# A change to a kernel

A Trainium2 kernel in Tile. Each change is traced through the code before it is run; then its result is given, and at the end why.

## The inputs

From the reference program:

~~~python
D_MODEL = 1024
BATCH = 1
SEQ = 512
DEPTH = 1
CTX_LEN = 256
GRID_W = 64
N_BRANCHES = 2
EPS = 1e-6
F32 = jnp.float32
DN_HEADS = 8
DN_DK = 128
DN_DV = 128
DN_CONV = 5
DN_CHUNK = 64
MLA_HEADS = 8
MLA_Q_RANK = 384
MLA_KV_RANK = 256
MLA_NOPE = 128
MLA_ROPE = 64
MLA_QK_DIM = MLA_NOPE + MLA_ROPE
MLA_V = 128
Q_BLOCK = 128
ROPE_BASE = 10000.0
N_EXPERTS = 16
EC_CAPACITY = 2
EXPERT_FF = 1408
DN_QKV_DIM = 2 * DN_HEADS * DN_DK + DN_HEADS * DN_DV
OFF_Z = DN_QKV_DIM
OFF_ALPHA = OFF_Z + DN_HEADS * DN_DV
OFF_BETA = OFF_ALPHA + 2 * DN_HEADS
OFF_CQ = OFF_BETA + 2 * DN_HEADS
OFF_CKV = OFF_CQ + MLA_Q_RANK
OFF_KROPE = OFF_CKV + MLA_KV_RANK
OFF_GATE = OFF_KROPE + MLA_ROPE
D_IN = OFF_GATE + N_BRANCHES * D_MODEL
IN_OFFSETS = (OFF_Z, OFF_ALPHA, OFF_BETA, OFF_CQ, OFF_CKV, OFF_KROPE, OFF_GATE)
kernel_name = "hybrid_deltanet_mla_ec_moe_dit_block"
_drawn_inputs = setup_inputs
def setup_inputs(seed: int = 0) -> dict:
    key = jax.random.key(seed)
    ks = jax.random.split(key, 26)
    d = D_MODEL
    nrm = lambda k, shape, scale: jax.random.normal(k, shape, F32) * scale
    gain = lambda k, n: 1.0 + 0.02 * jax.random.normal(k, (DEPTH, n), F32)
    dt = jnp.exp(jax.random.uniform(ks[10], (DEPTH, 2, DN_HEADS), F32, math.log(1e-3), math.log(1e-1)))
    return {
        'x': nrm(ks[0], (BATCH, SEQ, d), 1.0),
        'c': nrm(ks[1], (BATCH, d), 1.0),
        'ctx': nrm(ks[2], (BATCH, CTX_LEN, d), 1.0),
        'c_ctx': nrm(ks[3], (d,), 1.0),
        'ada_w': nrm(ks[4], (DEPTH, d, 6 * d), d ** -0.5),
        'ada_b': nrm(ks[5], (DEPTH, 6 * d), 0.02),
        'norm1_g': gain(ks[6], d),
        'norm2_g': gain(ks[7], d),
        'w_in': nrm(ks[8], (DEPTH, d, D_IN), d ** -0.5),
        'conv_w': nrm(ks[9], (DEPTH, DN_CONV, DN_QKV_DIM), DN_CONV ** -0.5),
        'a_log': jnp.log(jax.random.uniform(ks[11], (DEPTH, 2, DN_HEADS), F32, 1.0, 16.0)),
        'dt_bias': dt + jnp.log(-jnp.expm1(-dt)),
        'dn_norm_g': gain(ks[12], DN_DV),
        'w_out_a': nrm(ks[13], (DEPTH, DN_HEADS * DN_DV, d), (DN_HEADS * DN_DV) ** -0.5),
        'q_a_norm_g': gain(ks[14], MLA_Q_RANK),
        'w_uq': nrm(ks[15], (DEPTH, MLA_Q_RANK, MLA_HEADS * MLA_QK_DIM), MLA_Q_RANK ** -0.5),
        'kv_a_norm_g': gain(ks[16], MLA_KV_RANK),
        'w_ukv': nrm(ks[17], (DEPTH, MLA_KV_RANK, MLA_HEADS * (MLA_NOPE + MLA_V)), MLA_KV_RANK ** -0.5),
        'q_norm_g': gain(ks[18], MLA_QK_DIM),
        'k_norm_g': gain(ks[19], MLA_QK_DIM),
        'w_out_b': nrm(ks[20], (DEPTH, MLA_HEADS * MLA_V, d), (MLA_HEADS * MLA_V) ** -0.5),
        'w_o': nrm(ks[21], (DEPTH, d, d), d ** -0.5),
        'router_w': nrm(ks[22], (DEPTH, d, N_EXPERTS), d ** -0.5),
        'w_gate': nrm(ks[23], (DEPTH, N_EXPERTS, d, EXPERT_FF), d ** -0.5),
        'w_up': nrm(ks[24], (DEPTH, N_EXPERTS, d, EXPERT_FF), d ** -0.5),
        'w_down': nrm(ks[25], (DEPTH, N_EXPERTS, EXPERT_FF, d), EXPERT_FF ** -0.5),
    }
def setup_inputs(seed=0):
    import zlib
    import numpy as np
    out = dict(_drawn_inputs(seed))
    spreads = {}
    factors = {'norm1_g': 3.512,
     'norm2_g': 2.926,
     'dn_norm_g': 4.648,
     'q_a_norm_g': 8.0,
     'kv_a_norm_g': 8.0,
     'q_norm_g': 8.0,
     'k_norm_g': 8.0}
    for name, (base, spread) in spreads.items():
        noise = np.random.default_rng([zlib.crc32(name.encode()), seed]).standard_normal(out[name].shape)
        drawn = base * np.exp(spread * noise) if base else spread * noise
        out[name] = jnp.asarray(drawn.astype(out[name].dtype))
    for name, factor in factors.items():
        out[name] = (out[name] * factor).astype(out[name].dtype)
    return out
~~~

## The kernel

This version passes the check below. Parts that the changes do not touch are left out, as marked.

~~~python
import math
from contextlib import ExitStack
from itertools import chain
import numpy as np
import concourse.bass as bass
import concourse.tile as tile
from concourse import mybir
from concourse._compat import with_exitstack
F32 = mybir.dt.float32
F32R = mybir.dt.float32r
BF16 = mybir.dt.bfloat16
AF = mybir.ActivationFunctionType
OP = mybir.AluOpType
AX = mybir.AxisListType
PSUM = bass.MemoryType.PSUM
DRAM = bass.MemoryType.DRAM
P = 128
D = 1024
KT = 8
SEQ = 512
CTX = 256
TOK = SEQ + CTX
NH = 8
EPS = 1e-6
RANK_Q = 384
RANK_KV = 256
ROPE = 64
QKD = 192
NE = 16
CAP = 64
FF = 1408
C_Q, C_K, C_V, C_Z, C_AL, C_CQ, C_CKV, C_KR, C_GT = 0, 1024, 2048, 3072, 4096, 4128, 4512, 4768, 4832
PRM = dict(yh=2, ne=2, me=7, eb=5, xl=4, zr=3.5, ring=(3, 1, 2, 6, 7, 8, 0, 4, 5), d3=3, ma=1, s3=1, r3=1.5, p0=40, h0=41, jc=100, c1=5, c2=1, ql=7, ql2=1, xe='ddap', p2=1, pin=7, qb=1, sl=0, wb=2, da=3, rb=3, mf=0, wv=1, yl=14, ai=4, am=130, ph=112, pp=113, va=110, sc=120, ld=1.22, la=1.0, lm=1.44, cm=1.03, stop=0, seed=None, gc=(0, 0, 4, 16, 16), ch=3, hp=0, rk=20, rz=30, rc=40, rg=25, ra=45, aa=2, lat=1.0, zp=1, gpre=1, ahead=6, rgate=10)
STEP_F = [4, 5, 0, 1, 2, 3]
STEP_B = [5, 4, 3, 2, 1, 0]
_COLS = {}
def _const_array():
    p = np.arange(P)[:, None]
    f = np.arange(P)[None, :]
    parts = [
        ("ident", (p == f)),
        ("nh", np.full((P, 1), -0.5)),
        ("half", np.full((P, 1), 0.5)),
# ... lines 44 to 69 left out
CONST = _const_array()
class _Job:
    def __init__(self, gen, after, lock):
        self.gen, self.after, self.need, self.guard = gen, list(after), lock, None
        self.done, self.ready, self.holds = False, 0.0, False
class _Emit:
    def __init__(self):
        self.jobs, self.clock, self.owner = [], 0.0, None
    def add(self, rank, gen, after=(), lock=False):
        j = _Job(gen, after, lock)
        j.rank = rank
        self.jobs.append(j)
        self.jobs.sort(key=lambda x: x.rank)
        return j
# ... lines 84 to 114 left out
    def until(self, *jobs):
        while any(not j.done for j in jobs):
            self.step()
def mm3(nc, out, wh, wl, xh, xl, first, last):
    nc.tensor.matmul(out, wh, xh, start=first, stop=False)
    nc.tensor.matmul(out, wh, xl, start=False, stop=False)
    nc.tensor.matmul(out, wl, xh, start=False, stop=last)
class _Pinned:
    def __init__(self, tc, engine):
        self._tc, self._e = tc, engine
    def __getattr__(self, name):
        f = getattr(self._e, name)
        return lambda *a, **kw: self._tc.keep_in_program_order(f(*a, **kw))
class _Together:
    def __init__(self, tc, engine):
        self._tc, self._e, self._first = tc, engine, True
    def __getattr__(self, name):
        f = getattr(self._e, name)
        def call(*a, **kw):
            if self._first:
                self._first = False
                return f(*a, **kw)
            with self._tc.high_priority():
                return self._tc.keep_in_program_order(f(*a, **kw))
        return call
@with_exitstack
def hybrid_block(ctx: ExitStack, tc: tile.TileContext, I, out, dbg=None):
    nc = tc.nc
    dbg = dbg or {}
    def tap(name, ap):
        if name in dbg:
            nc.sync.dma_start(dbg[name], ap)
    def opened(**kw):
        cm = tc.tile_pool(bufs=1, **kw)
        return cm.__enter__(), lambda: cm.__exit__(None, None, None)
    def kept(**kw):
        return ctx.enter_context(tc.tile_pool(bufs=1, **kw))
    LATE = dict(reuse_waits="tile")
    NCST = _COLS["cos"][0]
    cp = kept(name="cp")
    ce, ce_close = opened(name="ce")
    sm_cm = tc.tile_pool(name="sm", bufs=2)
    sm = sm_cm.__enter__()
    dr = kept(name="dr", space=DRAM)
    st_cm = tc.tile_pool(name="st", bufs=2)
    st = st_cm.__enter__()
    ps, ps_close = opened(name="ps", space=PSUM)
    psd, psd_close = opened(name="psd", space=PSUM)
    hq, hq_close = opened(name="hq", side="right", **LATE)
    hp, hp_close = opened(name="hp", side="right")
    def pmm(shape, name):
        return ps.tile(shape, F32, tag="mm", name=name, bufs=2)
    flip = [0]
    def ptr(shape, name):
        flip[0] ^= 1
        return ps.tile(shape, F32, tag=f"t{flip[0]}", name=name)
    def pdn(shape, name):
        return psd.tile(shape, F32, tag="dn", name=name, bufs=4)
    CUT = [0, _COLS["half"][1], _COLS["iota"][1], NCST]
    csts = [pool.tile([P, b - a], F32, name=f"cst{i}") for i, (pool, a, b) in enumerate(zip((cp, cp, ce), CUT, CUT[1:]))]
    nc.sync.dma_start(csts[0], I["cst"][:, 0:CUT[1]])
    def K(n):
        a, b = _COLS[n]
        i = sum(a >= c for c in CUT[1:])
        return csts[i][:, a - CUT[i]:b - CUT[i]]
    ident = K("ident")
    ya_d = [dr.tile([2 * P, SEQ], F32, name=f"ya_d{p}") for p in range(4)]
    yb_d = [dr.tile([2 * P, SEQ], F32, name=f"yb_d{p}") for p in range(4)]
    ma_d = dr.tile([D, SEQ], F32, name="ma_d")
    cq_d = dr.tile([RANK_Q, SEQ], F32, name="cq_d")
    ckv_d = dr.tile([RANK_KV, TOK], F32, name="ckv_d")
    gt_d = dr.tile([2 * D, SEQ], F32, name="gt_d")
    mod_d = dr.tile([2, D], F32, name="mod_d")
    def rsqrt(out_ap, in_ap, scale):
        nc.gpsimd.tensor_scalar(out_ap, in_ap, scale, EPS, op0=OP.mult, op1=OP.add)
        nh = K("nh")
        for _ in range(len(out_ap.shape) - 2):
            nh = nh.unsqueeze(2)
        nc.gpsimd.tensor_tensor(out_ap, out_ap, nh.to_broadcast(list(out_ap.shape)), op=OP.pow)
    cl = ce.tile([P, KT, 32], F32, name="cl")
# ... lines 195 to 198 left out
    abw = gp.tile([P, KT, 96], F32, name="abw")
    alv = gp.tile([P, 2, 16], F32, name="alv")
    vw, vw_close = opened(name="vw")
    vr, vr_close = opened(name="vr")
    VR = vr.tile([P, 2, P], F32, name="VR")
    xn = []
    for t in range(6):
        xt = vw.tile([P, D], F32, name=f"xt{t}")
# ... lines 207 to 209 left out
    row = 0
    VOFF = {}
# ... lines 212 to 222 left out
    ss0 = vr.tile([P, 6], F32, name="ss0")
    junk0 = st.tile([P, D], BF16, tag="whi", name="junk0")
    XT = vr.tile([P, KT, TOK], F32, name="XT")
    VT = cp.tile([P, row], F32, name="VT")
    CW = ce.tile([P, 120], F32, name="CW")
    V = lambda n: VT[:, VOFF[n][0]:VOFF[n][1]]
    CWv = CW.rearrange("p (t f) -> p t f", t=5)
    mods = {}
    def ada(q, raw_tile, banks, ahead):
        raws, pa = [], []
        def load(n):
            for k in range(len(raws), min(KT, n)):
                raw = raw_tile(f"aw{q}_{k}")
                nc.sync.dma_start(raw, I["ada_w"][0, k * P:(k + 1) * P, q * D:(q + 1) * D])
                raws.append(raw)
        for k0 in (0, 4):
            load(k0 + ahead)
            yield 0, 8, None
            if not pa:
                pa = [banks([P, 512], f"pa{q}_{h}") for h in range(2)]
            run = _Together(tc, nc.tensor)
            for h in range(2):
                for g in (3, 2, 1, 0):
                    run.matmul(pa[h][32 * g:32 * g + 32, :], cl[:, k0 + g, :],
                                     raws[k0 + g][:, h * 512:(h + 1) * 512], start=(k0 == 0), stop=(k0 == 4))
            yield 1.7, 0, None
        m = raws[KT - 1]
        for h in range(2):
            nc.scalar.activation(m[:, h * 512:(h + 1) * 512], pa[h], AF.Copy)
        yield 0, 2, None
        r = cp.tile([P, KT, 2], F32, name=f"mod{q}")
        b0 = VOFF["ada_b"][0] + q * KT
        for k0 in (0, 4):
# ... lines 256 to 262 left out
        yield 0.9, 1, None if q in (2, 5) else "-"
        if q in (2, 5):
            pr = banks([KT, P], f"pr{q}")
            rc = ce.tile([P, KT], F32, name=f"rc{q}")
            nc.vector.tensor_copy(rc, r[:, :, 0])
            nc.tensor.transpose(pr, rc, ident)
            rr = ce.tile([KT, P], F32, name=f"rr{q}")
# ... lines 270 to 272 left out
    def load_split(src, kt, m, name, lo_eng=None, tiles=None):
        raw, wh, wl = tiles or (st.tile([P, kt, m], F32, tag="raw", name=f"raw_{name}", **RAW),
                                st.tile([P, kt, m], F32R, tag="whi", name=f"wh_{name}", **WB),
                                st.tile([P, kt, m], F32R, tag="wlo", name=f"wl_{name}", **WB))
        issued[name] = nc.sync.dma_start(raw, src).ins
        nc.scalar.activation(wh, raw, AF.Copy)
        (lo_eng or nc.gpsimd).tensor_sub(wl, raw, wh.bitcast(F32))
        return wh, wl
    em = _Emit()
    em.tc = tc
    NB = 4
    TE, SE, VE, GP = (_Pinned(tc, e) for e in (nc.tensor, nc.scalar, nc.vector, nc.gpsimd))
    HT = [hp.tile([P, 2, 2, 2, SEQ], F32R, tag=f"h{i}", name=f"ht{i}") for i in range(2)]
    HT = [HT[i // 2][:, i % 2] for i in range(NB)]
    HC = hq.tile([P, 3, 2, 2, CTX], F32R, tag="V", name="hc0")
    HC = [HC[:, i] for i in range(3)] + [hq.tile([P, 2, 2, CTX], F32R, tag="QN", name="hc1")]
    hx = lambda k, l: HT[k // 2][:, k % 2, l]
    hc = lambda k, l: HC[k // 2][:, k % 2, l]
    SEG = ((slice(0, 512), 0), (slice(512, TOK), 1))
    md = ce.tile([P, NB, 2, 2, 2], F32, name="md")
    gs1 = ce.tile([P, NB, 2, 2], F32, name="gs1")
    FIRST = (("k0", C_K), ("q0", C_Q), ("v0", C_V), ("k1", C_K + P))
    first = {}
    aq, raws = [], []
    def load_block(i):
        a = vr.tile([P, 2, KT, 2 * P], F32, tag="aq", name=f"aq{i}", bufs=3)
        for l in (1, 0):
            nc.sync.dma_start(a[:, l], I["ada_w"][0, :, l * D + i * 256:l * D + i * 256 + 256].rearrange("(k p) c -> p k c", p=P))
        aq.append(a)
    def load_first(j):
        nm, c0 = FIRST[j]
        raw = st.tile([P, KT, P], F32, tag="raw", name=f"raw_{nm}")
        nc.sync.dma_start(raw, w_in[:, :, c0:c0 + P])
        raws.append(raw)
    def split_first(j):
        nm, _ = FIRST[j]
        if j < 2:
            w = [st.tile([P, KT, P], F32R, tag=("whi", "wlo")[l], name=f"wf{j}{l}") for l in range(2)]
        else:
            w = [vw.tile([P, KT, P], F32R, tag=f"xt{2 * j - 2 + l}", name=f"wf{j}{l}") for l in range(2)]
        SE.activation(w[0], raws[j], AF.Copy)
        GP.tensor_sub(w[1], raws[j], w[0].bitcast(F32))
        first[nm] = (w, pdn([P, 512], f"pl_{nm}"))
    def vectors():
        pt = ptr([P, 2, P], "ptv")
        TE.transpose(pt[:, 0, :row], VR[:row, 0, :], ident[:row, :row])
        TE.transpose(pt[:, 1, :120], VR[:120, 1, :], ident[:120, :120])
        VE.tensor_copy(VT, pt[:, 0, :row])
        VE.tensor_copy(CW, pt[:, 1, :120])
        SE.activation(cl[:, :, 0:2].rearrange("p k m -> p m k"),
                      VT[:, 0:16].rearrange("p (m k) -> p m k", k=KT), AF.Silu)
    def norm(t):
        SE.activation(junk0, xn[t], AF.Square, accum_out=ss0[:, t:t + 1])
        rsqrt(ss0[:, t:t + 1], ss0[:, t:t + 1], 1.0 / D)
        VE.tensor_scalar(xn[t], xn[t], ss0[:, t:t + 1], None, op0=OP.mult)
    def tokens(k):
        pl = (pmm if k in (4, 5) else pdn)([P, 512], f"pl{k}")
        for t in range(4):
            TE.transpose(pl[:, t * P:(t + 1) * P], xn[t][:, k * P:(k + 1) * P], ident)
        if k < 4:
            VE.tensor_copy(XT[:, k, 0:512], pl)
        else:
            SE.activation(XT[:, k, 0:512], pl, AF.Copy)
    def tokens_ctx(k):
        pc = ptr([P, 256], f"pcx{k}")
        for t in range(2):
            TE.transpose(pc[:, t * P:(t + 1) * P], xn[4 + t][:, k * P:(k + 1) * P], ident)
        SE.activation(XT[:, k, 512:], pc, AF.Copy)
    def modulate(i):
        pa = pmm([P, 512], f"pa{i}")
# ... lines 343 to 347 left out
        m = vw.tile([P, 512], F32, tag="ms", name=f"ms{i}", bufs=2)
# ... lines 349 to 362 left out
        for sl, j in SEG:
            if j:
                yield
            for kk in range(2):
                k, h = 2 * i + kk, (HC if j else HT)[i][:, kk]
                if j == 0:
                    ys[kk] = vw.tile([P, TOK], F32, tag=f"xt{kk}", name=f"hm{k}")
# ... lines 370 to 377 left out
    def begin(i, *names):
        for nm in names:
            w, pl = first[nm]
            for q, l in ((0, 0), (0, 1), (1, 0)):
                for k in (2 * i, 2 * i + 1):
                    TE.matmul(pl, w[q][:, k], hx(k, l), start=(k + q + l == 0), stop=(k == KT - 1 and q == 1))
# ... lines 384 to 441 left out
    abh = st.tile([P, KT, 96], F32R, tag="whi", name="abh")
    abl = st.tile([P, KT, 96], F32R, tag="wlo", name="abl")
# ... lines 444 to 466 left out
    ab = st.tile([P, 6, 96], F32, name="ab", bufs=1)
    beta = st.tile(G3, F32, name="beta", bufs=1)
    gg = st.tile(G3, F32, name="gg", bufs=1)
    eg = st.tile(G3, F32, name="eg", bufs=1)
    neg = st.tile(G3, F32, name="neg", bufs=1)
    aT = st.tile(G3, F32, name="aT", bufs=1)
    dss = st.tile(G3, F32, name="dss", bufs=1)
    def gates():
        pl, pc = yield from proj(0, 96, "ab", True, (abh, abl))
        abT = gp.tile([96, TOK], F32, name="abT")
# ... lines 477 to 485 left out
        xg = gp.tile(G3, F32, name="xg")
        e = gp.tile(G3, F32, name="e")
        u = gp.tile(G3, F32, name="u")
        lnu = gp.tile(G3, F32, name="lnu")
# ... lines 490 to 498 left out
        z0 = gp.tile(G3, F32, name="z0")
# ... lines 500 to 515 left out
        dsc = gp.tile(G3, F32, name="dsc")
# ... lines 517 to 530 left out
    junk = st.tile([P, QKD], BF16, name="junk", bufs=1)
    def conv(pl, pc, ft, y, name):
        n_ = TOK if pc is not None else SEQ
        x = cx.tile([P, TOK], F32, tag="cx", name=f"cx_{name}", bufs=3)
# ... lines 535 to 545 left out
    def to_tokens(y, nt, name):
        for t0 in range(0, nt, 4):
            n = min(4, nt - t0)
            p_ = ptr([P, 4, P], f"ptn_{name}{t0}")
            for t in range(n):
                nc.tensor.transpose(p_[:, t], y[:, (t0 + t) * P:(t0 + t + 1) * P], ident)
            yield p_, t0, n
    def power(out_ap, in_ap, which):
        c = K(which)
        for _ in range(len(out_ap.shape) - 2):
            c = c.unsqueeze(2)
        nc.gpsimd.tensor_tensor(out_ap, in_ap, c.to_broadcast(list(out_ap.shape)), op=OP.pow)
    QK, QV, Z = {}, {}, {}
    NK, SK, RQ = {}, {}, {}
    def pair_tiles(p):
        if p in QK:
            return
        pool = dp if p % 2 else dq
        QK[p] = pool.tile([P, 2, 2, TOK], F32, tag="qk", name=f"qk{p}")
        QV[p] = pool.tile([P, 2, SEQ + TOK], F32, tag="qv", name=f"qv{p}")
        NK[p] = sm.tile([P, 6, 2], F32, tag="nk", name=f"nk{p}")
        SK[p] = sm.tile([P, 6, 2], F32, tag="sk", name=f"sk{p}")
        RQ[p] = sm.tile([P, 4, 2], F32, tag="rq_", name=f"rq_{p}")
# ... lines 569 to 597 left out
    def head_v(h):
        p, a = divmod(h, 2)
        pair_tiles(p)
        y = cx.tile([P, TOK], F32, tag="cy", name=f"cy{h}", bufs=1)
        pl, pc = yield from proj(C_V + h * P, P, f"v{h}", True)
        conv(pl, pc, 16 + h, y, f"v{h}")
        yield 0, 8, "-"
        vt = QV[p][:, a, 512:].rearrange("p (t d) -> p t d", d=P)
        for p_, t0, m in to_tokens(y, 6, f"v{h}"):
            nc.vector.tensor_mul(vt[:, t0:t0 + m], p_[:, :m],
                                 SK[p][:, t0:t0 + m, a:a + 1].to_broadcast([P, m, P]))
        yield 0.7, 1, None
    def head_z(h):
        p, a = divmod(h, 2)
        Z[h] = dp.tile([P, SEQ], F32, tag="z", name=f"z{h}", bufs=2)
        pl, _ = yield from proj(C_Z + h * P, P, f"z{h}")
        nc.scalar.activation(Z[h], pl, AF.Silu)
        yield 0, 1, "-"
    def spill(c0, dst, i, nm, ctx_=False):
        pl, pc = yield from proj(c0 + i * P, P, f"{nm}{i}", ctx_)
        f = cx.tile([P, TOK], F32, tag="cx", name=f"f{nm}{i}", bufs=3) if ctx_ or not late else \
            late[0].tile([P, SEQ], F32, tag="f", name=f"f{nm}{i}", bufs=4)
        nc.scalar.activation(f[:, :SEQ], pl, AF.Copy)
        if ctx_:
            nc.scalar.activation(f[:, SEQ:], pc, AF.Copy)
        nc.sync.dma_start(dst[i * P:(i + 1) * P, :], f[:, :TOK if ctx_ else SEQ])
        yield 0, 1, "-"
    late, DN, held = [], {}, []
    def prepare(p):
        qk, qv = QK[p], QV[p]
        if p < 3:
            W = kv.tile([P, 24, P], F32, tag="V", name=f"W{p}")
            A = kv.tile([P, 16, P], F32, tag="A", name=f"A{p}")
            A = [A[:, 0:8], A[:, 8:16]]
        else:
            W = hq.tile([P, 24, P], F32, tag="V", name=f"W{p}")
            A = [hq.tile([P, 8, P], F32, tag="QN", name=f"A{p}0"),
                 late[0].tile([P, 8, P], F32, tag="A", name=f"A{p}1")]
# ... lines 636 to 639 left out
        ik = sm.tile([P, 6, 2], F32, tag="ik", name=f"ik{p}")
        bp = sm.tile([P, 6, 2, 2], F32, tag="bp", name=f"bp{p}")
        dsp = sm.tile([P, 6, 2], F32, tag="dsp", name=f"dsp{p}")
# ... lines 643 to 647 left out
        def decay(t):
            lat = t < 4
            GH = pdn([P, 4, P], f"GH{p}{t}")
# ... lines 651 to 655 left out
            Dm = kv.tile([P, 4, P], F32, tag="D", name=f"D{p}{t}", bufs=2)
# ... lines 657 to 665 left out
        def use(t, GH, Dm):
# ... lines 667 to 677 left out
            if lat:
                Dp = dp.tile([P, 2, P], F32, tag="Dp", name=f"Dp{p}{t}")
# ... lines 680 to 692 left out
        DN[p] = W, A, bp, dsp
    def inverse(p):
        W, A, bp, _ = DN[p]
        inv = dp.tile([P, 3, 32, 32], F32, tag="inv", name=f"inv{p}")
        E = kv.tile([P, 24, 64], F32, tag="E", name=f"E{p}")
        Dg, R, X = inv[:, 0], inv[:, 1], inv[:, 2]
        nc.gpsimd.memset(Dg[:, :, 24:32], 0.0)
        for b in range(4):
            q = slice(32 * b, 32 * b + 32)
            nc.scalar.activation(Dg[q, :, 0:24].rearrange("p i m -> p m i"), W[q, :, q], AF.Copy)
        nc.vector.transpose(R, Dg)
        nc.gpsimd.memset(X, 0.0)
        nc.gpsimd.memset(X.rearrange("p i j -> p (i j)")[:, 0:1024:33], 1.0)
        for j in range(31):
            n = 31 - j
            tmp = dp.tile([P, 272], F32, tag="tmp", name=f"tmp{p}{j}", bufs=2)
            tv = tmp[:, :n * (j + 1)].rearrange("p (i c) -> p i c", c=j + 1)
            nc.vector.tensor_mul(tv, R[:, j + 1:32, j:j + 1].to_broadcast([P, n, j + 1]),
                                 X[:, j:j + 1, 0:j + 1].to_broadcast([P, n, j + 1]))
            nc.vector.tensor_sub(X[:, j + 1:32, 0:j + 1], X[:, j + 1:32, 0:j + 1], tv)
            if j % 4 == 3:
                yield 0, 4, None
        VX = inv[:, 0].rearrange("p i m -> p (i m)").rearrange("p (m i) -> p m i", i=32)
        XR = inv[:, 1].rearrange("p i m -> p (i m)").rearrange("p (m i) -> p m i", i=32)
        nc.vector.transpose(VX.rearrange("p m i -> p i m"), X)
        nc.vector.transpose(XR.rearrange("p m j -> p j m"), X.rearrange("p i j -> p j i"))
        yield 0, 5, None
        W5 = W.rearrange("p (s d a) c -> p s d a c", d=2, a=2)
        E5 = E.rearrange("p (s d a) c -> p s d a c", d=2, a=2)
        V5 = VX[:, 0:24].rearrange("p (s d a) c -> p s d a c", d=2, a=2)
        R5 = XR[:, 0:24].rearrange("p (s d a) c -> p s d a c", d=2, a=2)
        Y1 = inv[:, 2].rearrange("p i j -> p (i j)")[:, 0:768].rearrange("p (m c) -> p m c", c=32)
        blk = lambda b: slice(32 * b, 32 * b + 32)
        fq = lambda b: slice(32 * (b % 2), 32 * (b % 2) + 32)
        pYs = {m0: pdn([P, 12, 32], f"pY{p}{m0}") for m0 in (0, 12)}
        run = _Together(tc, nc.tensor)
        for m in range(24):
            for h in range(2):
                b0, b1 = blk(2 * h), blk(2 * h + 1)
                run.matmul(pYs[m // 12 * 12][b1, m % 12], W[b0, m, b1], XR[b0, m, :], start=True, stop=True)
        for m0 in (0, 12):
            for h in range(2):
                b1 = blk(2 * h + 1)
                nc.scalar.activation(Y1[b1, m0:m0 + 12], pYs[m0][b1], AF.Copy, scale=-1.0)
            ss = slice(m0 // 4, m0 // 4 + 3)
            for dirn in range(2):
                src = R5 if dirn else V5
# ... lines 740 to 750 left out
        run = _Together(tc, nc.tensor)
# ... lines 752 to 772 left out
        run = _Together(tc, nc.tensor)
# ... lines 774 to 782 left out
        run = _Together(tc, nc.tensor)
# ... lines 784 to 802 left out
        if p == 3:
            A1 = dp.tile([P, 8, P], F32, tag="inv", name="A31")
# ... lines 805 to 807 left out
    def scan(p, zjobs):
        qk, qv = QK[p], QV[p]
        W, A, bp, dsp = DN[p]
        kT = lambda a, t: qk[:, a, 0, t * P:(t + 1) * P]
        kt = lambda a, t: qk[:, a, 1, t * P:(t + 1) * P]
        qT = lambda a, t: qv[:, a, t * P:(t + 1) * P]
        vt = lambda a, t: qv[:, a, 512 + t * P:512 + (t + 1) * P]
        O = dp.tile([P, 4, 2, P], F32, tag="O", name=f"O{p}")
        S = [None, None]
        T = lambda tag, nm, bufs=2: dp.tile([P, 2, P], F32, tag=tag, name=nm, bufs=bufs)
        for s in range(6):
# ... lines 819 to 875 left out
            if lat:
                for d in range(2):
                    po2 = pdn([P, 2, P], f"o2{p}{s}{d}")
                    for a in range(2):
                        nc.tensor.matmul(po2[:, a], A[(s - 2) // 2][:, (s - 2) % 2 * 4 + 2 * d + a], vn[d][:, a],
# ... lines 881 to 887 left out
        tap(f"O{p}", O)
        r = sm.tile([P, 4, 2], F32, name=f"ro{p}", tag="ro")
# ... lines 890 to 897 left out
        yield 0, 6, None
        while not all(j.done for j in zjobs):
            yield 0, 0.5, None
        for a in range(2):
            h = 2 * p + a
            py = pdn([P, 512], f"py{p}{a}")
            for t in range(4):
                nc.tensor.transpose(py[:, t * P:(t + 1) * P], O[:, t, a], ident)
# ... lines 906 to 908 left out
    seq, A_jobs, zj, dn, dp_, dd = [], {}, {}, {}, {}, {}
    def add_heads(p, after=()):
        A_jobs[p] = []
        for h in (2 * p, 2 * p + 1):
            for f in (head_k, head_q, head_v):
                j = em.add(PRM['rk'] + p, f(h), after=list(after) + seq[-PRM['ch']:len(seq) - PRM['ch'] + 1], lock=True)
                seq.append(j)
                A_jobs[p].append(j)
    add_heads(0)
    jg = em.add(PRM['rgate'], gates(), after=A_jobs[0][:1], lock=True)
    em.until(jg, A_jobs[0][3])
    vw_close()
    gp_close()
    kv, kv_close = opened(name="kv", **LATE)
    dp, dp_close = opened(name="dp", **LATE)
    ones_b = cp.tile([P, 2, P], BF16, name="ones_b")
    nc.vector.tensor_copy(ones_b[:, 0], K("ut"))
    nc.vector.tensor_copy(ones_b[:, 1], K("ones"))
    fills = [em.add(PRM['rc'], spill(C_CQ, cq_d, i, "cq"), lock=True) for i in range(3)]
    fills += [em.add(PRM['rc'] + 1, spill(C_CKV, ckv_d, i, "ckv", True), lock=True) for i in range(2)]
    rot = [0]
    def raw4(n):
        rot[0] += 1
        return st.tile([P, D], F32, tag=("raw", "whi", "wlo")[rot[0] % 3], name=n)
    for p in range(4):
        if p:
            add_heads(p, after=[dn[p - 2]] if p > 1 else ())
        prev = [dn[p - 1]] if p else []
        zj[p] = [em.add(PRM['rz'] + p if p < 3 else PRM['zr'], head_z(2 * p + a), after=prev + (A_jobs[p] if p else A_jobs[0]), lock=True)
                 for a in range(2)]
        if p < 3 or not PRM["s3"]:
            dd[p] = em.add(p, prepare(p), after=A_jobs[p] + prev)
            dp_[p] = em.add(p, inverse(p), after=[dd[p]])
            dn[p] = em.add(p, scan(p, zj[p]), after=[dp_[p]])
        fills += [em.add(PRM['rg'], spill(C_GT, gt_d, i, "gt"), after=prev if PRM['gpre'] else [], lock=True)
                  for i in range(PRM['gc'][p], PRM['gc'][p + 1])]
    aj = []
    def add_ada(qs, rank, after):
        for q in qs:
            aj.append(em.add(rank, ada(q, raw4, pmm, PRM['ahead']), after=after + aj[-1:], lock=True))
            aj[-1].guard = lambda: held
    add_ada(range(2, 2 + PRM['ai']), PRM['ra'], A_jobs[PRM['aa']])
    em.until(*A_jobs[3], *fills[:5])
    cx_close()
    cz, cz_close = opened(name="cz", side="right", **LATE)
    late.append(cz)
    dd[3] = em.add(PRM["d3"], prepare(3))
    dp_[3] = em.add(PRM["r3"], inverse(3), after=[dd[3], dp_[2]])
    dn[3] = em.add(3, scan(3, zj[3]), after=[dp_[3], dn[2]])
    em.until(dn[2], *fills, dp_[3])
    cz_close()
    dq_close()
    ml, ml_close = opened(name="ml", side="right", **LATE)
    cqs = ml.tile([P, 3, 2, SEQ], F32R, name="cqs")
    ckvs = ml.tile([P, 2, 2, TOK], F32R, name="ckvs")
    trig = kv.tile([P, 2, 4, ROPE], F32, tag="D", name="trig", bufs=2)
    vecs = kv.tile([P, 4 * P], F32, tag="D", name="vecs", bufs=2)
    gq, gk, mq, rkv, sspe, rkv2 = (vecs[:, a:b] for a, b in zip((0, 192, 384, 388, 394, 400), (192, 384, 388, 394, 400, 406)))
    ke = kv.tile([P, 2048], F32, tag="A", name="ke")
    kne = ke[:, 0:1536].rearrange("p (t a d) -> p t a d", t=6, a=2)
    kpe = ke[:, 1536:1920].rearrange("p (t d) -> p t d", d=ROPE)
    cosT, sinT = trig[:, 0], trig[:, 1]
    def rope(eng, x, tmp, rep, outs):
        s5 = sinT.rearrange("p t (a b f) -> p t a b f", a=2, b=2)
        x6 = x.rearrange("p t h (a b f) -> p t h a b f", a=2, b=2)
        t6 = tmp.rearrange("p t h (a b f) -> p t h a b f", a=2, b=2)
        for b in range(2):
            for a_ in range(2):
                eng.tensor_mul(t6[:, :, :, a_, b], x6[:, :, :, a_, 1 - b],
                               s5[:, :, a_, b].unsqueeze(2).to_broadcast([P, 4, rep, 16]))
        eng.tensor_mul(x, x, cosT.unsqueeze(2).to_broadcast([P, 4, rep, ROPE]))
        for o in outs:
            eng.tensor_add(o, x, tmp)
    w_uq = I["w_uq"][0].rearrange("(k p) c -> p k c", p=P)
    w_ukv = I["w_ukv"][0].rearrange("(k p) c -> p k c", p=P)
    WQ, WKV = {}, {}
    def load_wq(p):
        WQ[p] = early[0] if p == 1 else (at if p % 2 else ml).tile([P, 2, 3, 384], F32R, tag="u", name=f"wq{p}")
        for k0, n in ((0, 2), (2, 1)):
            raw = st.tile([P, n, 384], F32, tag="raw", name=f"wqr{p}{k0}")
            nc.sync.dma_start(raw, w_uq[:, k0:k0 + n, p * 384:(p + 1) * 384])
            nc.scalar.activation(WQ[p][:, 0, k0:k0 + n], raw, AF.Copy)
            nc.gpsimd.tensor_sub(WQ[p][:, 1, k0:k0 + n], raw, WQ[p][:, 0, k0:k0 + n].bitcast(F32))
    def load_wkv(p):
        WKV[p] = load_split(w_ukv[:, :, p * 512:(p + 1) * 512], 2, 512, f"ukv{p}")
        held.append(p)
    def compressed():
        rawq = ml.tile([P, 2304], F32, tag="u", name="crawq")[:, 0:1536].rearrange("p (k t) -> p k t", k=3)
        rawk = kv.tile([P, 2, TOK], F32, tag="E", name="crawk")
        sq = ke[:, 0:1536]
        U = kv.tile([P, 24, P], F32, tag="V", name="U_").rearrange("p a t -> p (a t)")
# ... lines 1000 to 1013 left out
        for nm, raw, sq, n, nt, dst, gn, sums in (("q", rawq, sq.rearrange("p (k t) -> p k t", k=3), 3, 4, cqs, "q_a_norm_g", mq),
                                                  ("k", rawk, sq.rearrange("p (k t) -> p k t", k=2), 2, 6, ckvs, "kv_a_norm_g", rkv)):
# ... lines 1016 to 1037 left out
    def split_evac(src, hi, lo):
        nc.scalar.activation(hi, src, AF.Copy)
        nc.vector.tensor_sub(lo, src, hi.bitcast(F32))
    hold = []
    QN_, KN_, VT_, RK_, U_, RQN = {}, {}, {}, {}, {}, {}
    HD, PM = {}, {}
    def prep_q(p):
# ... lines 1045 to 1047 left out
        W_ = WQ[p]
        qn = qno if p % 2 else kv.tile([P, 4, 2, QKD], F32, tag="E", name=f"qn{p}")
        rq = sm.tile([P, 2, 4, 2], F32, tag="rq", name=f"rq{p}")
# ... lines 1051 to 1064 left out
        U = pool.tile([P, 2304], F32, tag="u", name=f"U{p}")
# ... lines 1066 to 1071 left out
    def prep_kv(p):
# ... lines 1073 to 1076 left out
        Vt = (hq if p % 2 else kv).tile([P, 6, 2, 2, P], F32R, tag="V", name=f"V{p}")
        rk = sm.tile([P, 6, 2], F32, tag="rk", name=f"rk{p}")
# ... lines 1079 to 1098 left out
        rkn = sm.tile([P, 6, 2], F32, tag="rkn", name=f"rkn{p}")
# ... lines 1100 to 1104 left out
    def prep_head(h):
# ... lines 1106 to 1109 left out
        if not HD:
            hold.append(hp.tile([P, 4096], F32R, tag="h0", name="kq"))
        kq = hold[0]
        QN = (at if h % 2 else hq).tile([P, 2, SEQ], F32R, tag="QN", name=f"QN{h}")
        QA = kq[:, 3072 + h % 2 * 512:3584 + h % 2 * 512]
        if h % 2:
            KN = at.tile([P, 2, TOK], F32R, tag="KN", name=f"KN{h}")
            KA = at.tile([P, TOK], F32R, tag="KA", name=f"KA{h}")
            KL = early[3]
        else:
            KN, KA, KL = kq[:, 0:1536].rearrange("p (l t) -> p l t", l=2), kq[:, 1536:2304], kq[:, 2304:3072]
# ... lines 1121 to 1150 left out
    def scores(h):
        QN, QA, KN, KA, KL = HD[h]
        Pm = early[1][h] if h < 2 else at.tile([P, 4, TOK], F32, tag="Pm", name=f"Pm{h}", bufs=2)
        for t in range(4):
            q_ = slice(t * P, (t + 1) * P)
            mx = sm.tile([P, 4], F32, tag="mx", name=f"mx{h}{t}", bufs=4)
            s_ = pss.tile([P, 2, 512], F32, tag="S", name=f"pS{h}{t}", bufs=2)
# ... lines 1158 to 1174 left out
    def values(h):
        p, a = divmod(h, 2)
        Pm, Vt = PM[h], VT_[p]
        po = ps.tile([P, SEQ], F32, tag="t1", name=f"po{h}")
        prev = None
        for kt_ in range(7):
            if kt_ < 6:
                p_ = ps.tile([P, SEQ], F32, tag="t0", name=f"pPT{h}{kt_}")
                for t in range(4):
                    nc.tensor.transpose(p_[:, t * P:(t + 1) * P], Pm[:, t, kt_ * P:(kt_ + 1) * P], ident)
                PT = at.tile([P, 2, SEQ], F32R, tag="PT", name=f"PT{h}{kt_}", bufs=2) if h or kt_ > 1 else early[2][kt_]
# ... lines 1186 to 1198 left out
    def add_pair(p):
        prev = [jh[2 * p - 3]] if p > 1 else [jc]
        jq[p] = em.add(PRM['pp'] if p else PRM['p0'], prep_q(p), after=prev)
        jkv[p] = em.add(PRM['pp'] if p else PRM['p0'], prep_kv(p), after=prev + ([jv[2 * p - 3]] if p > 1 else []))
    def add_prep(h):
        p = h // 2
        jh[h] = em.add(PRM['ph'] if h else PRM['h0'], prep_head(h), after=[jq[p], jkv[p]] + ([js[h - 2]] if h > 1 else []) +
                       ([jh[h - 1]] if h % 2 else []), lock=True)
    def add_att(h):
        js[h] = em.add(PRM['sc'], scores(h), after=[jh[h]] + ([js[h - 1]] if h else []) + ([jv[h - 2]] if h > 1 else []))
        jv[h] = em.add(PRM['va'], values(h), after=[js[h]] + ([jv[h - 1]] if h else []))
    add_pair(0)
    em.until(*zj[3])
    odd = hp.tile([P, 4096], F32, tag="h1", name="odd")
# ... lines 1213 to 1219 left out
    at, at_close = opened(name="at", **LATE)
    early = [at.tile([P, 2, 3, 384], F32R, tag="u", name="wq1"),
             [at.tile([P, 4, TOK], F32, tag="Pm", name=f"Pm{h}", bufs=2) for h in range(2)],
             [at.tile([P, 2, SEQ], F32R, tag="PT", name=f"PT0{k}", bufs=2) for k in range(2)],
             at.tile([P, TOK], F32R, name="KLo")]
# ... lines 1225 to 1240 left out
    def load_y(tiles, src, nm):
        for k in range(4):
            raw = st.tile([P, 2, SEQ], F32, tag="raw", name=f"yraw{nm}{k}", **RAW)
            nc.sync.dma_start(raw, src[k].rearrange("(k p) t -> p k t", p=P))
            y = tiles[k]
            nc.scalar.activation(y[:, :, 0], raw, AF.Copy)
            (nc.gpsimd if k % 2 or nm == "b" else nc.vector).tensor_sub(y[:, :, 1], raw, y[:, :, 0].bitcast(F32))
            yield 0, PRM["yl"] if nm == "b" else 1, None
    def gates_of(i, nm, dt):
        if i:
            gm = room[0].tile([P, 3, SEQ], F32, tag=("yo", "hd")[dt // PRM["yh"] % 2], name=f"gr{nm}{dt}", bufs=2)
            gr = gm[:, 0]
        else:
            if not gra:
                gra.append(hq.tile([P, 2, SEQ], F32, tag="QN", name="gra"))
# ... lines 1256 to 1263 left out
    QB = (nc.scalar, nc.sync, nc.gpsimd)[PRM["qb"]]
# ... lines 1265 to 1273 left out
        pa = pmm([P, SEQ], f"pm{nm}{dt}")
# ... lines 1275 to 1280 left out
    def out_a(Y):
        for dt in range(KT):
            if dt >= PRM["eb"] and room and len(early_b) < PRM['ne']:
                early_b.append(gates_of(1, "b", len(early_b)))
            gr, _ = gates_of(0, "a", dt)
            pa = yield from branch(0, "a", Y, dt, gr)
            nc.vector.tensor_mul(gr, pa, gr)
            nc.sync.dma_start(ma_d[dt * P:(dt + 1) * P, :], gr)
            yield 0, 0, None
    Ya = [ya.tile([P, 2, 2, SEQ], F32R, name=f"Ya{k}") for k in range(4)]
# ... lines 1291 to 1304 left out
    st_cm = tc.tile_pool(name="st3", bufs=2, **LATE)
    st = st_cm.__enter__()
    RAW["bufs"] = PRM["rb"]
    WB["bufs"] = PRM["wb"]
    Yb = [b.tile([P, 4, 2, SEQ], F32R, tag="big", name=f"Yb{i}") for i, b in enumerate((big, bg1))]
# ... lines 1310 to 1315 left out
    xm = [xp.tile([P, D], F32, name=f"xm{t}") for t in range(4)]
    m5 = xp.tile([P, 512], F32, name="m5")
    mo, mo_close = opened(name="mo", side="right", **LATE)
    MG = mo.tile([P, KT, 2, SEQ], F32R, name="MG")
    mod2 = mo.tile([P, D], F32, name="mod2")
    gr_p, gr_close = opened(name="grq", side="right", **LATE)
    rw = gr_p.tile([P, KT, NE], F32, name="rw")
    rwz = gr_p.tile([P, KT, 32], F32, name="rwz")
    rb = gr_p.tile([P, NE, KT], F32, name="rb")
    rs = gr_p.tile([P, NE], F32, name="rs")
    def late_loads():
        nc.scalar.dma_start(mod2, mod_d[0:1, :].to_broadcast([P, D]))
        for t in range(4):
            nc.scalar.dma_start(xm[t], I["x"][0, t * P:(t + 1) * P, :])
        for h in range(2):
            nc.scalar.dma_start(m5[64 * h:64 * h + 64], mod_d[1:2, h * 512:(h + 1) * 512].to_broadcast([64, 512]))
# ... lines 1332 to 1345 left out
    def load_wo(n, W_):
        for k in range(0, KT, 2):
            raw = st.tile([P, 2, 512], F32, tag="raw", name=f"woraw{n}{k}", **RAW)
            issued[f"woraw{n}{k}"] = nc.sync.dma_start(raw, I["w_o"][0, k * P:(k + 2) * P, n * 512:(n + 1) * 512].rearrange("(k p) t -> p k t", p=P)).ins
            if PRM['mf']:
                nc.gpsimd.tensor_mul(raw, raw, mod2[:, n * 512:(n + 1) * 512].unsqueeze(1).to_broadcast([P, 2, 512]))
            w2 = W_[k // 2]
            nc.scalar.activation(w2[:, :, 0], raw, AF.Copy)
            (nc.gpsimd if k % 4 else nc.vector).tensor_sub(w2[:, :, 1], raw, w2[:, :, 0].bitcast(F32))
            yield 0, 3, None
    WO0 = wx.tile([P, KT, 2, 512], F32R, tag="wx", name="WO0")
    WO = {0: [WO0[:, 2 * k:2 * k + 2] for k in range(4)]}
# ... lines 1358 to 1360 left out
    WO1 = [b.tile([P, 4, 2, 512], F32R, tag="big", name=f"WO1{i}") for i, b in enumerate((big, bg1))]
# ... lines 1362 to 1364 left out
    gs2 = xp.tile([P, KT], F32, name="gs2")
# ... lines 1366 to 1374 left out
    lb = xp.tile([P, NE], F32, name="lb")
    nc.vector.tensor_copy(lb, plb)
    nc.vector.tensor_mul(rwz[:, :, 0:NE], rw, gs2.unsqueeze(2).to_broadcast([P, KT, NE]))
    r2 = xp.tile([P, 5], F32, name="r2")
    m8 = xp.tile([NE, 8], F32, name="m8")
    m1 = xp.tile([P, 4], F32, name="m1")
    s1 = xp.tile([P, 4], F32, name="s1")
    nlg = xp.tile([P, 4, NE], F32, name="nlg")
    aff = xp.tile([P, 4, NE], F32, name="aff")
    slot = xp.tile([P, 4, NE], F32, name="slot")
    psr, psr_close = opened(name="psr", space=PSUM, **LATE)
    pa = psr.tile([NE, SEQ], F32, name="paT")
    cand = ex.tile([NE, CAP + 2 * P], F32, tag="og", name="cand")
    ident_b = xp.tile([NE, NE], BF16, name="ident_b")
    nc.vector.tensor_copy(ident_b, ident[:NE, :NE])
    def top(src, work, dst):
        for r in range(CAP // 8):
            best = dst[:, 8 * r:8 * r + 8] if dst is not None else m8
            nc.vector.max(best, src)
            if r < CAP // 8 - 1:
                nc.vector.match_replace(work, best, src, -1.0)
            src = work
    for n in range(2):
        if n:
            X2 = wx.tile([P, 4, 2, D], F32R, tag="wx", name="X2")
        for t in range(4):
            for c0, w in ((0, 256), (256, 256)) if n and t == 3 else ((0, 512),):
# ... lines 1402 to 1409 left out
                else:
                    tm = gr_p.tile([P, 512], F32, tag="gr", name=f"tm{n}{t}{c0}", bufs=2)
# ... lines 1412 to 1415 left out
            xT = gr_p.tile([P, KT, P], F32, tag="xT", name=f"xT{t}", bufs=2)
            x_ = gr_p.tile([P, D], F32, tag="x2", name=f"x2{t}")
# ... lines 1418 to 1434 left out
            zq = gr_p.tile([P, P], F32, tag="zq", name=f"zq{t}", bufs=2)
# ... lines 1436 to 1452 left out
            elif PRM["xe"][t] == "p":
                xn = gr_p.tile([P, D], F32, tag="x2", name=f"xn{t}")
                nc.gpsimd.tensor_scalar(xn, xm[t], r2[:, ts_], None, op0=OP.mult)
                nc.gpsimd.tensor_sub(X2[:, t, 1], xn, X2[:, t, 0].bitcast(F32))
            elif PRM["xe"][t] == "a":
                xn = gr_p.tile([P, D], F32, tag="x2", name=f"xn{t}")
# ... lines 1459 to 1472 left out
    GE = 4
    GW = GE * CAP
    XE = big.tile([P, 2, KT, GW], F32, tag="big", name="XE")
    OH = rp.tile([P, 4, GE, CAP], F32R, name="OH")
# ... lines 1477 to 1479 left out
    ge = ex.tile([NE, 2, SEQ], BF16, tag="og", name="ge")
# ... lines 1481 to 1486 left out
    mk = xp.tile([P, 2, 4, NE], BF16, name="mk")
# ... lines 1488 to 1500 left out
    ps3 = ctx.enter_context(tc.tile_pool(name="ps3", bufs=1, space=PSUM, reuse_waits="tile"))
    pe = lambda shape, tag, name, bufs=2: ps3.tile(shape, F32, tag=tag, name=name, bufs=bufs)
# ... lines 1503 to 1507 left out
        for k0 in (0, 2, 4, 6) if g else (2, 0, 4, 6):
# ... lines 1509 to 1521 left out
    ring0 = {k: k[0].tile([P, 3072], F32, tag=k[1], name=f"ring_{k[1]}") for k in ring}
    ring = [ring[i] for i in PRM["ring"]]
    npc = [0]
    def piece(m, name):
        slot_ = ring[npc[0] % len(ring)]
        npc[0] += 1
        w = ring0.pop(slot_, None)
        if w is None:
            w = slot_[0].tile([P, 3072], F32, tag=slot_[1], name=name)
        return w.rearrange("p (k f) -> p k f", k=3) if m == D else w[:, :2 * FF].rearrange("p (k f) -> p k f", k=2)
    halves = {}
    for k, tag in ((0, "hd"), (1, "hd"), (6, "yo"), (7, "yo")):
        halves[k] = ex.tile([P, FF], F32, tag=tag, name=f"w_gate0_{k}", bufs=2)
# ... lines 1535 to 1537 left out
    FA = 768
    ga = chain.from_iterable(gather(g) for g in range(4))
    GSTEP = {(0, "w_gate", 2): 2, (0, "w_gate", 4): 2}
    GSTEP.update({(e, "w_gate", k0): 1 for e in (1, 2, 4, 5, 8, 9) for k0 in (0, 4)})
    CH = ((0, 320), (320, 448))
    ys_ = []
    for e in range(NE):
# ... lines 1545 to 1566 left out
        og = ex.tile([P, 4, 2, CAP], F32, tag="og", name=f"og{e}")
# ... lines 1568 to 1573 left out
        yo = ex.tile([P, 3, 512], F32R, tag="yo", name=f"yo{e}", bufs=2)
        oT = yo[:, 2].rearrange("p (t s) -> p t s", t=4)
        nc.vector.tensor_scalar(oT, p_, 0.0, None, op0=OP.is_gt)
        gs = ex.tile([P, 1], F32, tag="gs", name=f"gs{e}", bufs=2)
        nc.vector.reduce_sum(gs, p_.rearrange("p t s -> p (t s)"), axis=AX.X)
        hh = ex.tile([P, 2, FA], F32, tag="hd", name=f"hd{e}", bufs=2)
# ... lines 1580 to 1628 left out
_INS = ["x", "c", "ctx", "c_ctx", "ada_w", "ada_b", "norm1_g", "norm2_g", "w_in", "conv_w", "a_log", "dt_bias",
        "dn_norm_g", "w_out_a", "q_a_norm_g", "w_uq", "kv_a_norm_g", "w_ukv", "q_norm_g", "k_norm_g", "w_out_b",
        "w_o", "router_w", "w_gate", "w_up", "w_down"]
def kernel(**inputs):
# ... lines 1633 to 1638 left out
    for n, a in given.items():
        arrays[f"in_{n}_dram"] = a
        aps[n] = nc.dram_tensor(f"in_{n}_dram", a.shape, mybir.dt.from_np(a.dtype), kind="ExternalInput").ap()
    out = nc.dram_tensor("out_0_dram", (1, SEQ, D), F32, kind="ExternalOutput").ap()
# ... lines 1643 to 1647 left out
~~~

## The check

Each version is built for the chip and then run in the instruction-level simulator with its race detector on. The run must end, and the outputs must be finite and agree with the reference within bounds. A version can fail by a data race, a semaphore race, a deadlock, NaN or inf, wrong values, a read of memory that it has not written, or a refusal by the build. The simulator fills memory that was never written with NaN and refuses most reads of bytes that still belong to an earlier tile. Tile gives a tile its slot at its first write; tiles of one tag take their slots in the order in which the code first writes them, while other ready work may be reordered; a deadlock over slots is found when the kernel is built.

## Change 1, to the kernel above

~~~diff
--- before.py
+++ after.py
@@ -40,6 +40,7 @@
     parts = [
         ("ident", (p == f)),
         ("nh", np.full((P, 1), -0.5)),
+        ("low16", -1.0 * (p % 32 >= 16)),
         ("half", np.full((P, 1), 0.5)),
         ("ones", np.ones((P, P))),
         ("nsel16", -1.0 * (p % 32 == np.arange(NE)[None, :])),
@@ -236,7 +237,7 @@
                 nc.sync.dma_start(raw, I["ada_w"][0, k * P:(k + 1) * P, q * D:(q + 1) * D])
                 raws.append(raw)
         for k0 in (0, 4):
-            load(k0 + ahead)
+            load(KT)
             yield 0, 8, None
             if not pa:
                 pa = [banks([P, 512], f"pa{q}_{h}") for h in range(2)]
@@ -703,26 +704,49 @@
         nc.vector.transpose(R, Dg)
         nc.gpsimd.memset(X, 0.0)
         nc.gpsimd.memset(X.rearrange("p i j -> p (i j)")[:, 0:1024:33], 1.0)
-        for j in range(31):
-            n = 31 - j
-            tmp = dp.tile([P, 272], F32, tag="tmp", name=f"tmp{p}{j}", bufs=2)
-            tv = tmp[:, :n * (j + 1)].rearrange("p (i c) -> p i c", c=j + 1)
-            nc.vector.tensor_mul(tv, R[:, j + 1:32, j:j + 1].to_broadcast([P, n, j + 1]),
-                                 X[:, j:j + 1, 0:j + 1].to_broadcast([P, n, j + 1]))
-            nc.vector.tensor_sub(X[:, j + 1:32, 0:j + 1], X[:, j + 1:32, 0:j + 1], tv)
-            if j % 4 == 3:
-                yield 0, 4, None
+        Y0 = E.rearrange("p m c -> p (m c)")[:, 0:768].rearrange("p (m c) -> p m c", c=32)
+        nc.gpsimd.memset(Y0[:, :, 16:32], 0.0)
+        def halves(t, row, col, n_row, n_col, step_row, step_col):
+            return bass.AP(t.tensor, t.offset + row * 32 + col,
+                           [list(t.ap[0]), [16 * 33, 2], [step_row, n_row], [step_col, n_col]])
+        for j in range(15):
+            n, c = 15 - j, j + 1
+            tmp = dp.tile([P, 128], F32, tag="tmp", name=f"tmp{p}{j}", bufs=2)
+            tv = tmp[:, :2 * n * c].rearrange("p (h i c) -> p h i c", h=2, c=c)
+            nc.vector.tensor_mul(tv, halves(R, j + 1, j, n, c, 32, 0), halves(X, j, 0, n, c, 0, 1))
+            xv = halves(X, j + 1, 0, n, c, 32, 1)
+            nc.vector.tensor_sub(xv, xv, tv)
+            if j % 5 == 4:
+                yield 0, 2.6, None
         VX = inv[:, 0].rearrange("p i m -> p (i m)").rearrange("p (m i) -> p m i", i=32)
         XR = inv[:, 1].rearrange("p i m -> p (i m)").rearrange("p (m i) -> p m i", i=32)
+        nc.vector.transpose(XR.rearrange("p m j -> p j m"), X.rearrange("p i j -> p j i"))
         nc.vector.transpose(VX.rearrange("p m i -> p i m"), X)
-        nc.vector.transpose(XR.rearrange("p m j -> p j m"), X.rearrange("p i j -> p j i"))
-        yield 0, 5, None
+        yield 0, 4, None
+        blk = lambda b: slice(32 * b, 32 * b + 32)
+        pa = pdn([P, 24, 16], f"pYa{p}")
+        run = _Together(tc, nc.tensor)
+        for m in range(24):
+            for b in range(4):
+                run.matmul(pa[blk(b), m], W[blk(b), m, blk(b)], XR[blk(b), m, 0:16], start=True, stop=True)
+        nc.scalar.activation(Y0[:, :, 0:16], pa, AF.Copy, scale=K("low16"))
+        yield 1.5, 1.5, None
+        pz = [pdn([P, 24, 16], f"pZa{p}{i}") for i in range(2)]
+        run = _Together(tc, nc.tensor)
+        for m in range(24):
+            for b in range(4):
+                run.matmul(pz[0][blk(b), m], VX[blk(b), m, :], Y0[blk(b), m, 0:16], start=True, stop=True)
+        for m in range(24):
+            for b in range(4):
+                run.matmul(pz[1][blk(b), m], Y0[blk(b), m, :], VX[blk(b), m, 16:32], start=True, stop=True)
+        nc.vector.tensor_add(XR[:, 0:24, 0:16], XR[:, 0:24, 0:16], pz[0])
+        nc.vector.tensor_add(VX[:, 0:24, 16:32], VX[:, 0:24, 16:32], pz[1])
+        yield 3.0, 1.0, None
         W5 = W.rearrange("p (s d a) c -> p s d a c", d=2, a=2)
         E5 = E.rearrange("p (s d a) c -> p s d a c", d=2, a=2)
         V5 = VX[:, 0:24].rearrange("p (s d a) c -> p s d a c", d=2, a=2)
         R5 = XR[:, 0:24].rearrange("p (s d a) c -> p s d a c", d=2, a=2)
         Y1 = inv[:, 2].rearrange("p i j -> p (i j)")[:, 0:768].rearrange("p (m c) -> p m c", c=32)
-        blk = lambda b: slice(32 * b, 32 * b + 32)
         fq = lambda b: slice(32 * (b % 2), 32 * (b % 2) + 32)
         pYs = {m0: pdn([P, 12, 32], f"pY{p}{m0}") for m0 in (0, 12)}
         run = _Together(tc, nc.tensor)
@@ -805,7 +829,7 @@
             nc.gpsimd.tensor_copy(A1, A[1])
             A[1] = A1
             yield 0, 2, None
-    def scan(p, zjobs):
+    def scan(p):
         qk, qv = QK[p], QV[p]
         W, A, bp, dsp = DN[p]
         kT = lambda a, t: qk[:, a, 0, t * P:(t + 1) * P]
@@ -885,6 +909,9 @@
                         nc.vector.tensor_add(t_[d], po2, t_[d])
                         nc.gpsimd.tensor_add(O[:, tt[d]], O[:, tt[d]], t_[d])
             yield 0.9, 0.5, None
+        DN[p] = O
+    def finish(p, zjobs):
+        O = DN[p]
         tap(f"O{p}", O)
         r = sm.tile([P, 4, 2], F32, name=f"ro{p}", tag="ro")
         for t in range(4):
@@ -906,7 +933,7 @@
             nc.vector.scalar_tensor_tensor(Z[h], py, V("dn_norm_g"), Z[h], op0=OP.mult, op1=OP.mult)
             nc.sync.dma_start(ya_d[p][a * P:(a + 1) * P, :], Z[h])
         yield 0.9, 0, None
-    seq, A_jobs, zj, dn, dp_, dd = [], {}, {}, {}, {}, {}
+    seq, A_jobs, zj, dn, dp_, dd, sc = [], {}, {}, {}, {}, {}, {}
     def add_heads(p, after=()):
         A_jobs[p] = []
         for h in (2 * p, 2 * p + 1):
@@ -932,14 +959,15 @@
         return st.tile([P, D], F32, tag=("raw", "whi", "wlo")[rot[0] % 3], name=n)
     for p in range(4):
         if p:
-            add_heads(p, after=[dn[p - 2]] if p > 1 else ())
-        prev = [dn[p - 1]] if p else []
-        zj[p] = [em.add(PRM['rz'] + p if p < 3 else PRM['zr'], head_z(2 * p + a), after=prev + (A_jobs[p] if p else A_jobs[0]), lock=True)
+            add_heads(p, after=[sc[p - 2]] if p > 1 else ())
+        prev = [sc[p - 1]] if p else []
+        zj[p] = [em.add(PRM['rz'] + p if p < 3 else PRM['zr'], head_z(2 * p + a), after=([dn[p - 1]] if p else []) + (A_jobs[p] if p else A_jobs[0]), lock=True)
                  for a in range(2)]
         if p < 3 or not PRM["s3"]:
             dd[p] = em.add(p, prepare(p), after=A_jobs[p] + prev)
             dp_[p] = em.add(p, inverse(p), after=[dd[p]])
-            dn[p] = em.add(p, scan(p, zj[p]), after=[dp_[p]])
+            sc[p] = em.add(p, scan(p), after=[dp_[p]])
+            dn[p] = em.add(p + 0.5, finish(p, zj[p]), after=[sc[p]])
         fills += [em.add(PRM['rg'], spill(C_GT, gt_d, i, "gt"), after=prev if PRM['gpre'] else [], lock=True)
                   for i in range(PRM['gc'][p], PRM['gc'][p + 1])]
     aj = []
@@ -954,7 +982,8 @@
     late.append(cz)
     dd[3] = em.add(PRM["d3"], prepare(3))
     dp_[3] = em.add(PRM["r3"], inverse(3), after=[dd[3], dp_[2]])
-    dn[3] = em.add(3, scan(3, zj[3]), after=[dp_[3], dn[2]])
+    sc[3] = em.add(3, scan(3), after=[dp_[3], sc[2]])
+    dn[3] = em.add(3.5, finish(3, zj[3]), after=[sc[3], dn[2]])
     em.until(dn[2], *fills, dp_[3])
     cz_close()
     dq_close()
~~~

### Trace

1. The hunks in order.
 - `_const_array`: a [128,1] column `low16` is added between `nh` and `half`.
 - `ada`: `load(k0 + ahead)` becomes `load(KT)`. It touches `st` tags raw/whi/wlo (2 slots each) through `raw4`.
 - `inverse`: 31 substitution steps become 15 over two 16x16 halves. `tmp` shrinks from 272 to 128. A view `Y0` of `E` is added, plus three `pdn` tiles [P,24,16], matmuls, and adds into `XR` and `VX`. The two transposes swap.
 - `scan` is split into `scan` and `finish`. `O` passes through `DN[p]`.
 - Job graph: a dict `sc` is added. Heads, prepare and gt spills wait on `sc`; z jobs still wait on `dn`.

2. Constant. `CUT[1] = _COLS["half"][1]`, and `low16` precedes `half`, so `K("low16")` gives i=0 and lies in `csts[0]`, which the `I["cst"][:, 0:CUT[1]]` DMA fills. The other offsets follow from `_COLS`. `csts[0]` grows by 4 bytes. Values are -0.0 for p%32<16 and -1 otherwise, both finite.

3. `ada`. Does loading eight tiles into six slots jam? `rot` cycles three tags, so raws 0..5 fill six slots, raw 6 needs the slot of raw 0 or raw 3, and raw 7 needs that of raw 1. Their DMAs are coded ahead of the matmuls that read raws 0..3. A slot is taken at first write, and raw 6 waits for the release of raw 0 or raw 3, either of which follows k0=0 matmuls. Those read `cl`, raws 0..3 and `pa`, nothing of raws 6 or 7. So the k0=0 group runs, slots free, and raws 6 and 7 land before the k0=4 group.

4. Could another user of those tags slip between? The yield there is `yield 0, 8, None`, and jobs of this sort are added with `lock=True`; the lock code in `step` is left out. A later tile of the same tag would only queue behind raw 7, and the k0=0 matmuls need no such tile. The only pinned matmuls printed in `inverse` read W, XR, VX and E views, never `st`. At the second pass `load(KT)` has an empty range. No cycle is found.

5. Indices of `halves`. `R` and `X` are rows of 32. Stride 16*33=528 moves 16 rows and 16 columns.
 - j=0: n=15, c=1. R[1..15,0] times X[0,0], second half R[17..31,16] times X[16,16].
 - j=7: n=8, c=8, 2*64=128 elements, exactly `tmp`.
 - j=14: n=1, c=15, 30 elements. The largest R offset is 15*32+14+528=1022, below 1024.
 Partition comes from `t.ap[0]`, and three free dims follow. The output of `tensor_sub` equals its first input exactly. The hand-built AP keeps `t.tensor` and `t.offset`, so it names the same tile.

6. What the transposes give. Dg[32b+r,i,m]=W[r,i], so R[32b+m,i,r]=W[r,i], meaning L[i,r]=W[r,i]. X becomes the block-diagonal inverse diag(Ai,Ci). Then XR[32b+i,m,j]=X[i,j] and VX[32b+c,m,i]=X[i,c]. XR overwrites R and VX overwrites Dg, both already consumed, so swapping the two is harmless.

7. `pa`: out[i,c] = sum over r of W[r,i]*XR[r,c] = (L X)[i,c] for c<16. Rows 16..31 hold B*Ai; rows 0..15 are unwanted. `scale=K("low16")` zeroes the latter and negates the former. The Trainium skill's ScalarE page allows a [128,1] scale operand. Y0 columns 0:16 come from this activation and columns 16:32 from the `memset`, so all 32 columns used as stationary in `pz[1]` are written.

8. `pz[0]`: sum over k of X[i,k]*Y0[k,c] = -Ci*B*Ai in rows 16..31, zero above. Adding to XR[:, :, 0:16] completes the inverse. `pz[1]`: sum over k of Y0[k,c]*X[16+i,k], the transpose of the same block, added to VX columns 16:32. Signs and orientation agree with the removed recurrence.

9. PSUM. [P,24,16] fp32 is 1536 bytes, within one 2 KiB bank. Each matmul uses start and stop true, so clearing bits over a quadrant loses no sum. Are four row tiles in one bank a collision? Row tile b writes only partitions 32b..32b+31, so each quadrant has one row tile. The skill's PSUM page records the row-tile error for one bank and one quadrant. Each `tensor_add` has only one PSUM input.

10. `dn` slots: `pa` is consumed before its yield, `pz` takes two, then `pYs` two, as before. The peak across yields does not rise.

11. `E`: it is now first written by gpsimd at the head of `inverse`. E of the previous pair comes earlier in code, since dp_[3] waits dp_[2] and others follow `sc`. Later writes to `E` after `Y0` are ordered by the tracked accesses of one tile. Lines 740 to 802 are left out.

12. `finish` reads O through `DN[p]`, set at the end of `scan`, and its job follows `sc[p]`. Names on its printed lines (r, O, Z, zjobs, h, py) exist. Its lines 890 to 897 are left out, and whether they use a scan local is not judged.

13. O has one slot in `dp`. Could scan(p+1) be coded before finish(p)? `sc[p+1]` does not wait for `dn[p]`; finish(p) may idle on z jobs of rank 30+. If so, O of p+1 waits for the release of O of p. A cycle would need py, queued behind scan(p+1)'s `dn` tiles, while those tiles cannot drain until O is writable. Printed late steps drain po2 into `t_`, not O; the first-visit write is left out. finish(p) has rank p+0.5, ahead of scan(p+1), and prepare plus inverse of p+1 intervene. The cycle stays possible, unproved.

14. Reuse by others: prepare(p+1) overwrites W and A only after `sc[p]`, their last printed reader. Heads p+2 take QK slots after `sc[p]`, and finish's printed lines read no QK. Z slots rotate safely because z(p+1) waits for `dn[p]`. `dq_close` follows dn[2], which implies sc[2].

15. Weighing. The block inverse is correct in algebra, bounds and banks. The riskiest new access is the Y0 stationary read, closed by the `memset` of columns 16:32. The remaining exposure is a slot deadlock over `O` and `dn`, dependent on unseen emission. A pass is forecast.

Verdict before the run: it passes the check (chance of passing: 70 in 100).

### Result

The version deadlocked.

~~~text
DeadlockException: Deadlock detected!
Tile kq_8120 (needed by I-8122, InstMemset from kernel.py::1151) is waiting for a slot of tag 'h0' of pool 'hp' (bufs=1); all of that tag's slots are held by ht0_139.
Tile U__7537 (needed by I-7630, InstTensorTensor from kernel.py::1037) is waiting for a slot of tag 'V' of pool 'kv' (bufs=1); all of that tag's slots are held by W2_4473.
Tile crawk_7536 (needed by I-7539, InstDMACopy from kernel.py::1030) is waiting for a slot of tag 'E' of pool 'kv' (bufs=1); all of that tag's slots are held by E3_6642.
Tile O2_5725 (needed by I-5886, InstTensorTensor from kernel.py::907) is waiting for a slot of tag 'O' of pool 'dp' (bufs=1); all of that tag's slots are held by O1_4026.
Tile t230_5928 (needed by I-5929, InstActivation from kernel.py::868) is waiting for a slot of tag 't' of pool 'dp' (bufs=2); all of that tag's slots are held by t220_5841, t221_5847.
Tile vn230_5937 (needed by I-5938, InstMatmult from kernel.py::873) is waiting for a slot of tag 'dn' of pool 'psd' (bufs=4); all of that tag's slots are held by o1230_5925, o1231_5931, o2220_5883, o2221_5887.
Tile aw3_6_6782 (needed by I-6783, InstDMACopy from kernel.py::237) is waiting for a slot of tag 'raw' of pool 'st' (bufs=2); all of that tag's slots are held by aw3_0_6770, aw3_3_6776.
Tile z4_6674 (needed by I-6721, InstActivation from kernel.py::615) is waiting for a slot of tag 'z' of pool 'dp' (bufs=2); all of that tag's slots are held by z2_4399, z3_6380.
Tile pa3_0_6900 (needed by I-6902, InstMatmult from kernel.py::137) is waiting for a slot of tag 'mm' of pool 'ps' (bufs=2); all of that tag's slots are held by pl_z4_6681, pl_z5_6729.
Tile aw3_7_6784 (needed by I-6785, InstDMACopy from kernel.py::237) is waiting for a slot of tag 'whi' of pool 'st' (bufs=2); all of that tag's slots are held by aw3_1_6772, aw3_4_6778.
If the tiles on a line above must be live at the same time, raise bufs= for their tag or give some of them another tag.
[cut]
~~~

## Trying a fix

Step 13 found the cycle. `O2_5725` waits for `O1_4026`, whose last reader `finish(1)` needs `py` tiles of `dn`; all four slots hold scan 2's `o1230`, `o1231`, `o2220`, `o2221`. `sc[p]` lacks `dn[p - 1]`; `sc[3]` has the same slip.

~~~diff
--- before.py
+++ after.py
@@ -967,5 +967,5 @@
             dd[p] = em.add(p, prepare(p), after=A_jobs[p] + prev)
             dp_[p] = em.add(p, inverse(p), after=[dd[p]])
-            sc[p] = em.add(p, scan(p), after=[dp_[p]])
+            sc[p] = em.add(p, scan(p), after=[dp_[p]] + ([dn[p - 1]] if p else []))
             dn[p] = em.add(p + 0.5, finish(p, zj[p]), after=[sc[p]])
         fills += [em.add(PRM['rg'], spill(C_GT, gt_d, i, "gt"), after=prev if PRM['gpre'] else [], lock=True)
@@ -983,5 +983,5 @@
     dd[3] = em.add(PRM["d3"], prepare(3))
     dp_[3] = em.add(PRM["r3"], inverse(3), after=[dd[3], dp_[2]])
-    sc[3] = em.add(3, scan(3), after=[dp_[3], sc[2]])
+    sc[3] = em.add(3, scan(3), after=[dp_[3], dn[2]])
     dn[3] = em.add(3.5, finish(3, zj[3]), after=[sc[3], dn[2]])
     em.until(dn[2], *fills, dp_[3])
~~~

Every reader of `O` of pair p is now coded before the next `O` and its `dn` tiles, so the cycle cannot form. The waits of z4, `pa3_0` and `aw3_6` led back to it. Prepare and inverse still overlap `finish`, and no space is added. A wait for z jobs stood inside the old scan too. Left are faults that the deadlock hid: the `ada` loads queued in `st`, or a race or wrong value in the block inverse. Chance of passing: 77 in 100.

The patched version passed the check.

The run confirms that coding `finish(p-1)` before scan(p) removes the cycle, and the check finds no second fault behind it; the patched version was not run on a chip. The patch cures the fault for the check. It gives up coding scan(p) alongside the previous `finish`, while prepare and inverse of p may still be coded ahead of it. No run tested `load(KT)`, or either edited line, alone.

## Why change 1 failed

The rule that decides is in the check's text: tiles of one tag are first written in the order in which the code writes them. With one slot for `O`, the code that reads the old `O` must not need a tile that queues behind tiles of the new scan which cannot be freed until the new `O` is writable.

Before the change, one `scan` job filled `O` and read it out. The next scan was chained behind it through `prev` or `dn[2]`, so the `py` tiles always came first.

On a chip. The build stops while the instructions are being ordered, so no program exists and nothing reaches a chip.

The trace in hindsight. Step 13 named the cycle, then discounted it: "finish(p) has rank p+0.5, ahead of scan(p+1), and prepare plus inverse of p+1 intervene." Rank cannot move a job that yields until its `zjobs` are done. For p=1 those jobs have rank `PRM['rz'] + p`, 31, behind scan(2) at 2, and no `after` list orders scan(2) behind them.

The step also took comfort in "Printed late steps drain po2 into `t_`, not O". The next printed line, `nc.gpsimd.tensor_add(O[:, tt[d]], O[:, tt[d]], t_[d])`, keeps `t_` alive until `O` is writable. `T` defaults to `bufs=2` and `dn` has four slots, so the drain stops soon after. That line could be read before the run; the first-visit write at which scan(2) stopped is in the lines left out.

Step 15 then forecast a pass on a cycle it had left open. The patched version passed with the block inverse of steps 5 to 9 and the `ada` loads of step 3 unchanged.

To carry over. When a job is split so that the reader of a one-slot tile becomes its own job, check that the next writer's job waits for that reader, not only for the filler, or that the reader needs no tile queued behind those that the blocked writer holds. A better rank orders nothing while the reader idles on other jobs, and its own tiles may queue behind the blocked writer's in a shared tag.
